# A change to a kernel

A Trainium2 kernel in Tile. Each change is traced through the code before it is run; then its result is given, and at the end why.

## The inputs

From the reference program:

~~~python
D_MODEL = 1024
BATCH = 1
SEQ = 256
DEPTH = 2
POOL_WINDOWS = (2, 4, 8, 16)
POOL_GROUPS = len(POOL_WINDOWS)
POOL_GROUP_DIM = D_MODEL // POOL_GROUPS
POOL_WIDTH = POOL_GROUPS * POOL_GROUP_DIM
ATTN_GROUPS = ((128, 1), (512, 4), (2048, 16))
HEADS_PER_GROUP = 4
N_HEADS = HEADS_PER_GROUP * len(ATTN_GROUPS)
HEAD_DIM = D_MODEL // 8
ATTN_WIDTH = N_HEADS * HEAD_DIM
ATTN_OUT = HEADS_PER_GROUP * HEAD_DIM
Q_BLOCK = 64
NEG_INF = -1e30
N_BUCKETS = 32
MAX_DISTANCE = 1024
D_FF = ((8 * D_MODEL // 3 + 255) // 256) * 256
CONV_WIDTH = 3
EPS = 1e-6
SPLITS = [int(s) for s in np.cumsum([POOL_WIDTH, ATTN_WIDTH, ATTN_WIDTH, ATTN_WIDTH, D_MODEL])]
IN_WIDTH = POOL_WIDTH + 3 * ATTN_WIDTH + 2 * D_MODEL
N_EVEN = (DEPTH + 1) // 2
N_ODD = DEPTH // 2
HGRN_DIM = D_MODEL // 2
HGRN_HEAD_DIM = 128
HGRN_HEADS = HGRN_DIM // HGRN_HEAD_DIM
HGRN_CHUNK = 64
S5_DIM = D_MODEL - HGRN_DIM
S5_GROUP = 16
S5_GROUPS = S5_DIM // S5_GROUP
S5_STATE = 64
S5_DT_MIN = 1e-3
def setup_inputs(seed=0):
    out = dict(first_inputs(seed))
    for name, value in second_inputs(seed + 1).items():
        if name != "x":
            out[name + "_2"] = value
    return out
def setup_inputs(seed=0):
    import zlib
    import numpy as np
    out = dict(_drawn_inputs(seed))
    spreads = {}
    factors = {'pool_scale': 2.943,
     'conv_b': 5.437,
     'norm_mix_g_2': 2.71,
     'norm_ffn_g_2': 2.87,
     'final_norm_g_2': 8.29,
     'hgrn_norm_g_2': 6.321,
     's5_a_re_2': 64.0,
     's5_a_im_2': 32.088,
     's5_log_dt_2': 31.768,
     's5_b_re_2': 43.904,
     's5_b_im_2': 45.08,
     's5_c_re_2': 44.056,
     's5_c_im_2': 44.656,
     's5_b_glu_2': 8.0,
     'mla_q_norm_g_2': 8.0,
     'mla_kv_norm_g_2': 8.0,
     'ffn_conv_b_2': 4.167}
    for name, (base, spread) in spreads.items():
        noise = np.random.default_rng([zlib.crc32(name.encode()), seed]).standard_normal(out[name].shape)
        drawn = base * np.exp(spread * noise) if base else spread * noise
        out[name] = __import__('jax').numpy.asarray(drawn.astype(out[name].dtype))
    for name, factor in factors.items():
        out[name] = (out[name] * factor).astype(out[name].dtype)
    return out
~~~

## The kernel

This version passes the check below. Parts that the changes do not touch are left out, as marked.

~~~python
import math
from contextlib import ExitStack
import numpy as np
import concourse.bass as bass
import concourse.tile as tile
from concourse import mybir
from concourse.masks import make_identity
F32 = mybir.dt.float32
F32R = mybir.dt.float32r
I32 = mybir.dt.int32
AF = mybir.ActivationFunctionType
ALU = mybir.AluOpType
# ... lines 13 to 15 left out
S = 256
D = 1024
FF = 2816
NF = FF // 128
# ... lines 20 to 48 left out
def _t5_buckets(rel):
    n = -rel
    half = 16
# ... lines 52 to 82 left out
def build(tc, A, O, stop=None):
# ... lines 84 to 86 left out
    with es:
        cp = pool(name="cp", bufs=1)
        wp = pool(name="wp", bufs=3)
        ap_ = pool(name="ap", bufs=2)
# ... lines 91 to 94 left out
        sp = stage.enter_context(tc.tile_pool(name="m1", bufs=2))
# ... lines 96 to 102 left out
        ident = cp.tile([128, 128], F32, name="ident")
# ... lines 104 to 113 left out
        nc.scalar.dma_start(out=edge, in_=A["edge"])
        nc.scalar.dma_start(out=cmask, in_=A["cmask"])
        nc.scalar.dma_start(out=freq, in_=A["freq"])
# ... lines 117 to 130 stand in the diff
            nc.tensor.matmul(out, lhsT=a[1], rhs=b[0], start=False, stop=stop)
        def bank(tag="mm"):
            return pp.tile([128, 512], F32, tag=tag, name="ps_" + tag, bufs={"mm": 4, "aux": 3, "sm": 1}[tag])
        def pair(t):
# ... lines 135 to 149 stand in the diff
        class Norm:
            def __init__(self, gain):
                self.g = gain
                self.X = split_pair("x")
                self.acc = ap_.tile([128, 2, S], F32, tag="acc", name="acc", bufs=1)
            def feed(self, k0, n):
                for k in range(k0, k0 + n):
                    nc.scalar.activation(self.X[0][:, k, :], h[:, k, :], AF.Copy, scale=self.g[:, k:k + 1])
                    nc.vector.scalar_tensor_tensor(
                        out=self.X[1][:, k, :], in0=h[:, k, :], scalar=self.g[:, k:k + 1],
                        in1=self.X[0][:, k, :].bitcast(F32), op0=ALU.mult, op1=ALU.subtract)
                self.squares(h, self.acc, k0, n)
# ... lines 162 to 171 left out
            def finish(self, perm=False):
                self.rs = rms_cols(self.acc, D, perm)
                self.rb = spread(self.rs)
        def sums(acc, nh, perm=False):
# ... lines 176 to 182 left out
        def rms_cols(acc, dim, perm=False, nh=2):
# ... lines 184 to 187 left out
            rs = ap_.tile([128, 4], F32, tag="rs", name="rs")
            nc.gpsimd.tensor_tensor(rs[:, :n], ms[:, :n], nhalf[:, :n], op=ALU.pow)
            return rs
        def spread(rs):
# ... lines 192 to 196 left out
            rb = ap_.tile([128, S], F32, tag="rb", name="rb")
# ... lines 198 to 215 left out
        for j in range(4):
            tr = ap_.tile([128, 768], F32, tag="hl", name="tr", bufs=4)
            for dst, row, off, st, n in ((0, j, 1, 2, 256), (256, 4 + j, 511, 1, 128),
                                         (384, 8 + j, 766, 1, 128), (512, j, 0, 2, 256)):
                src = bass.AP(tensor=sc0.tensor, offset=sc0.offset + row * 1024 + off, ap=[[st, 128], [1, n]])
                nc.gpsimd.dma_start(out=tr[:, dst:dst + n], in_=src)
            for a in (0, 384):
# ... lines 223 to 231 stand in the diff
            nc.vector.tensor_tensor(up[:, :, 8:264], ps, bc2(rb), op=ALU.mult)
            cur = up
            for lev, (a, b) in enumerate(((-1, 0), (-1, 1), (-2, 2), (-4, 4))[:gi + 1]):
                mg = (0, 1, 3, 7)[gi] if lev == 0 else ((0, 0, 2, 6)[gi] if lev == 1 else ((0, 0, 0, 4)[gi] if lev == 2 else 0))
                nx = sp.tile([128, 2, 272], F32, tag="pw", name="pw")
                lo, hi = 8 - mg, 264 + mg
                nc.gpsimd.tensor_tensor(nx[:, :, lo:hi], cur[:, :, lo + a:hi + a], cur[:, :, lo + b:hi + b], op=ALU.add)
                cur = nx
            e0 = sum(v - 1 for v in WIN[:gi])
            nl, nr = w // 2, w // 2 - 1
            eb = lambda a, n: edge[:, a:a + n].unsqueeze(1).to_broadcast([128, 2, n])
            nc.gpsimd.tensor_tensor(cur[:, :, 8:8 + nl], cur[:, :, 8:8 + nl], eb(e0, nl), op=ALU.mult)
            if nr:
# ... lines 245 to 252 stand in the diff
        def pool_proj(l, gi, P, po):
            ps = chunkA(A["w_pool"][l, gi], P, nk=2)
            for m in range(2):
                k = 2 * gi + m
                sc = V("pscale_%d" % l, k)
                nc.scalar.activation(po[0][:, k, :], ps[:, m, :], AF.Copy, scale=sc)
                nc.vector.scalar_tensor_tensor(out=po[1][:, k, :], in0=ps[:, m, :], scalar=sc,
                                               in1=po[0][:, k, :].bitcast(F32), op0=ALU.mult, op1=ALU.subtract)
# ... lines 261 to 272 stand in the diff
        par = [lambda t, i=i: t.rearrange("p (k c) -> p c k", c=2)[:, i, :] for i in range(2)]
        ckv = lambda t: t.rearrange("p (c k) -> p c k", c=2)
        kcv = lambda t: t.rearrange("p (k c) -> p c k", c=2)
        def v_group(l, g, X, rs, qkv):
            pss = chunkB([A["w_v"][l, g, c] for c in range(2)], X, nat if g == 0 else par)
            for t in range(2):
                r = rs[:, t:t + 1] if g == 0 else rs[:, 2 + t:3 + t]
# ... lines 280 to 301 left out
        def attention(l, j, qkv, ao):
            base = (j % 2) * 1536
            po = bank("aux")
            for t in range(2):
                T = lambda i: qkv[:, base + i * 256 + t * 128:base + i * 256 + t * 128 + 128]
# ... lines 307 to 325 left out
            nc.scalar.copy(kcv(ao[0][:, j, :]), ckv(po[:, :256]))
            nc.vector.tensor_tensor(kcv(ao[1][:, j, :]), ckv(po[:, :256]), kcv(ao[0][:, j, :].bitcast(F32)),
                                    op=ALU.subtract)
        def gates(l, m, X, rb):
            ps = chunkA(A["w_gate"][l, m], X)
            g = ap_.tile([128, 2, S], F32, tag="gate", name="gate", bufs=3)
            nc.vector.tensor_tensor(g, ps, bc2(rb), op=ALU.mult)
# ... lines 333 to 370 stand in the diff
            v_group(l, 2, X, rs, qkv)
            qk_head(l, 0, X, rb, qkv)
            for j in range(1, 4):
                qk_head(l, j, X, rb, qkv)
                attention(l, j - 1, qkv, ao)
            g = {0: gates(l, 0, X, rb), 1: gates(l, 1, X, rb)}
            attention(l, 3, qkv, ao)
            mg = split_pair("mg")
            for m in range(8):
                merge(l, m, g.pop(m), po, ao, mg)
                if m + 2 < 8:
                    g[m + 2] = gates(l, m + 2, X, rb)
# ... lines 383 to 395 stand in the diff
                a = ag[:, 0, :]
                w = [cw(j)[:, i:i + 1] for j in range(3)]
                j0 = shifts.index(0)
                nc.scalar.activation(c, a, AF.Identity, scale=w[j0], bias=cb[:, i:i + 1])
                for j, sh in enumerate(shifts):
                    if sh < 0:
                        o, s_ = slice(-sh, S), slice(0, S + sh)
                    elif sh > 0:
                        o, s_ = slice(0, S - sh), slice(sh, S)
                    else:
                        continue
                    nc.vector.scalar_tensor_tensor(out=c[:, o], in0=a[:, s_], scalar=w[j], in1=c[:, o],
                                                   op0=ALU.mult, op1=ALU.add)
                nc.scalar.activation(c, c, act)
# ... lines 410 to 424 stand in the diff
            def __init__(self, gf, gm):
                g = ap_.tile([128, 8], F32, tag="gg", name="gg", bufs=1)
# ... lines 427 to 433 stand in the diff
                    t = ap_.tile([128, S], F32, tag="cv", name="hg", bufs=2)
                    nc.gpsimd.tensor_scalar(t, h[:, k, :], self.gf[:, k:k + 1], None, op0=ALU.mult)
                    a = self.acc2[:, k % 2, :]
                    if k < 2:
                        nc.gpsimd.tensor_tensor(a, t, t, op=ALU.mult)
                    else:
                        nc.gpsimd.tensor_tensor(t, t, t, op=ALU.mult)
                        nc.gpsimd.tensor_tensor(a, a, t, op=ALU.add)
            def finish(self):
                r1 = rms_cols(self.acc, D)
                ps = sums(self.acc2, 2)
                r2 = ap_.tile([128, 4], F32, tag="ms", name="r2")
                nc.vector.tensor_tensor(r2[:, 0:2], r1[:, 0:2], r1[:, 0:2], op=ALU.mult)
                nc.vector.tensor_tensor(r2[:, 0:2], r2[:, 0:2], ps[:, 0:2], op=ALU.mult)
                nc.vector.tensor_scalar(r2[:, 0:2], r2[:, 0:2], 1.0 / D, EPS, op0=ALU.mult, op1=ALU.add)
                nc.gpsimd.tensor_tensor(r2[:, 2:4], r2[:, 0:2], nhalf[:, 0:2], op=ALU.pow)
                self.rs = ap_.tile([128, 4], F32, tag="rs", name="rs")
                nc.vector.tensor_tensor(self.rs[:, 0:2], r1[:, 0:2], r2[:, 2:4], op=ALU.mult)
                self.rb = spread(self.rs)
                rb1 = spread(r1)
                for k in range(8):
                    nc.vector.scalar_tensor_tensor(out=h[:, k, :], in0=h[:, k, :], scalar=self.gf[:, k:k + 1],
                                                   in1=rb1, op0=ALU.mult, op1=ALU.mult)
# ... lines 457 to 462 left out
        def cos_sin(cos, sin, th):
            nc.scalar.activation(sin, th, AF.Sin)
            nc.scalar.activation(cos, th, AF.Sin, scale=0.5)
            nc.vector.tensor_tensor(cos, cos, cos, op=ALU.mult)
            nc.vector.tensor_scalar(cos, cos, -2.0, 1.0, op0=ALU.mult, op1=ALU.add)
        class S5:
            def __init__(self):
# ... lines 470 to 479 stand in the diff
                nc.gpsimd.memset(two, 2.0)
                nc.vector.tensor_scalar(ld, ld, 1.0 / math.log(2.0), -160.0, op0=ALU.mult, op1=ALU.max)
                G2(dt, two, ld, op=ALU.pow)
                V2(t0, ar, dt, op=ALU.mult)
                nc.vector.tensor_scalar(t0, t0, 1.0 / math.log(2.0), -160.0, op0=ALU.mult, op1=ALU.max)
                G2(rho, two, t0, op=ALU.pow)
# ... lines 486 to 491 left out
                cs = P[:, 21:37, :].rearrange("p (c k) s -> p c k s", c=2)
# ... lines 493 to 502 left out
                V2(cr, xr, ar, op=ALU.mult)
                V2(t0, xi, ai, op=ALU.mult)
                V2(cr, cr, t0, op=ALU.add)
                V2(cr, cr, den, op=ALU.mult)
                V2(ci, xi, ar, op=ALU.mult)
# ... lines 508 to 567 stand in the diff
            d, lo, half, hg = [t[:, i, :] for i in range(4)]
            nc.vector.tensor_tensor(d, V("lb_0"), V("lb_1"), op=ALU.subtract)
            nc.scalar.activation(d, d, AF.Tanh, scale=0.5)
            nc.vector.tensor_scalar(half, d, -0.25, 0.25, op0=ALU.mult, op1=ALU.add)
            nc.vector.tensor_scalar(lo, d, 0.25, 0.75, op0=ALU.mult, op1=ALU.add)
            nc.vector.tensor_scalar(hg, V("hg"), 0.5, None, op0=ALU.mult)
            return lo, half, hg
        def split(dst, k, src, scale=None, eng=None):
            if scale is None:
                nc.scalar.copy(dst[0][:, k, :], src)
                (eng or nc.gpsimd).tensor_tensor(dst[1][:, k, :], src, dst[0][:, k, :].bitcast(F32), op=ALU.subtract)
            else:
                nc.scalar.activation(dst[0][:, k, :], src, AF.Copy, scale=scale)
# ... lines 581 to 588 stand in the diff
            q, F, P, gs, u = [w1[:, 4 * i:4 * i + 4, :] for i in range(5)]
            o_ = F
            flat = lambda t: t.rearrange("p a b -> p (a b)")
# ... lines 592 to 616 stand in the diff
                nc.scalar.activation(u[:, ut, :], t, AF.Gelu_apprx_tanh)
                split(z, ut, u[:, ut, :])
            def head_in(hd):
                ps = chunkA(A["w_eqf"][hd], X)
                nc.vector.tensor_tensor(q[:, hd, :], ps[:, 0, :], rb, op=ALU.mult)
# ... lines 622 to 627 left out
                for c in range(4):
                    cs = slice(c * 64, c * 64 + 64)
# ... lines 630 to 637 left out
            def head_core(hd):
# ... lines 639 to 641 left out
                st = stt[:, (hd % 2) * 384:(hd % 2) * 384 + 384]
# ... lines 643 to 655 left out
                pd = bank("aux")
# ... lines 657 to 664 left out
                po = bank("aux")
# ... lines 666 to 695 left out
            head_core(3)
            gate(1)
            for i in range(4):
# ... lines 699 to 712 stand in the diff
        def rope_tables():
            pos = ap_.tile([128, S], I32, tag="cv", name="pos", bufs=2)
            nc.scalar.dma_start(out=pos, in_=A["pos"])
            th = ap_.tile([128, 2, S], F32, tag="gate", name="th", bufs=3)
# ... lines 717 to 720 left out
        def rotate(dst, x):
            t = ap_.tile([128, 2, S], F32, tag="gate", name="rt", bufs=3)
            nc.gpsimd.tensor_tensor(t, x, bc2(cs2[:, 1]), op=ALU.mult)
            nc.vector.tensor_tensor(dst, x, bc2(cs2[:, 0]), op=ALU.mult)
# ... lines 725 to 732 stand in the diff
            qr = [w1[:, 16:18, :], w1[:, 18:20, :]]
            kr = w1[:, 20:22, :]
            kraw = w1[:, 22:24, :]
            vv = w2[:, 0:8, :].rearrange("p a b -> p (a b)")
            cq, ckv_ = w2[:, 8:11, :], w2[:, 11:13, :]
            qraw = [w2[:, 14:16, :], w2[:, 16:18, :]]
# ... lines 739 to 741 left out
            dsts = [w2[:, 8:10, :], w2[:, 10:12, :]]
            accq = ap_.tile([128, 2, S], F32, tag="acc", name="accq", bufs=1)
            def low_rank(x, gname, n, dst, dim):
                for k in range(n):
                    split(dst, k, x[:, k, :], scale=V(gname, k))
                a = accq[:, 0, :] if n == 3 else accq[:, 1, :]
                sq = ap_.tile([128, 2, S], F32, tag="sq", name="sq", bufs=1)
                nc.gpsimd.tensor_tensor(a, x[:, 0, :], x[:, 0, :], op=ALU.mult)
                for k in range(1, n):
                    nc.gpsimd.tensor_tensor(sq[:, 0, :], x[:, k, :], x[:, k, :], op=ALU.mult)
# ... lines 752 to 770 stand in the diff
                ps = chunkA(A["w_uq"][c], cq2, nk=3)
                if c < 2:
                    nc.vector.tensor_tensor(qraw[c], ps, bc2(rqb), op=ALU.mult)
                    rotate(qr[c], qraw[c])
                else:
                    nc.vector.tensor_tensor(qn[:, 2 * c - 4:2 * c - 2, :], ps, bc2(rqb), op=ALU.mult)
            qchunk(0)
            qchunk(1)
            for c in range(2):
                pss = chunkB([A["w_uv"][c]], ckv2, nat, nk=2)
                for t in range(2):
                    nc.scalar.activation(vv[:, t * 1024 + c * 512:t * 1024 + c * 512 + 512], pss[t], AF.Copy,
                                         scale=rk[:, t:t + 1])
# ... lines 784 to 787 left out
            def head(hd):
# ... lines 789 to 793 left out
                for t in range(2):
# ... lines 795 to 797 left out
                    for b in range(2):
                        nc.tensor.matmul(ps[:, o:o + n], lhsT=g[r, b, qs], rhs=kr[r, b, 0:n], start=False, stop=b == 1,
                                         tile_position=(32 * i, 0))
# ... lines 801 to 808 left out
                po = bank("aux")
# ... lines 810 to 819 left out
            nn = Norm(V("ffn2_1"))
            project_residual(lambda i: A["w_oo"][i], ao, nn, 1.0)
            return nn
        nm = Norm(V("norm1_0"))
        for i in range(4):
            nm.feed(2 * i, 2)
        for l in range(2):
            nm = mixer(l, nm)
# ... lines 828 to 830 left out
            if l == 0:
                nn = Norm(V("norm1_1"))
            else:
                stage.close()
                sp = stage.enter_context(tc.tile_pool(name="e2", bufs=2))
                s5 = S5()
                lbp = hgrn_params()
# ... lines 838 to 844 stand in the diff
                return
        for l in range(2):
            nm = even_layer(nm, s5, lbp) if l == 0 else odd_layer(nm)
# ... lines 848 to 850 left out
            if l == 0:
                stage.close()
                sp = stage.enter_context(tc.tile_pool(name="o2", bufs=2))
# ... lines 854 to 857 left out
            nn = Norm(V("mix2_1") if l == 0 else V("final2"))
# ... lines 859 to 861 left out
            nm = nn
# ... lines 863 to 865 left out
        nm.finish()
        for i in range(8):
            nc.vector.scalar_tensor_tensor(out=h[:, i, :], in0=h[:, i, :], scalar=V("final2", i), in1=nm.rb,
# ... lines 869 to 877 stand in the diff
    fm = lambda v: v.reshape(-1, 128).T
    vec = np.zeros((128, NVEC), np.float32)
# ... lines 880 to 905 left out
    win = f("w_in")
    q0, k0, v0, gp0, ga0 = 1024, 2560, 4096, 5632, 6656
# ... lines 908 to 910 left out
    up_cols = np.concatenate([np.concatenate([t128(i), FF + t128(i)]) for i in range(NF)])
    both = lambda fn: np.stack([fn(0), fn(1)])
    A["w_u"] = both(lambda l: _tiles(win[l, :, :1024]))
    A["w_qk"] = both(lambda l: _tiles(win[l][:, qk_cols]).reshape(4, 3, 128, 2048))
    tokw = lambda w, nk, n: (w.reshape(w.shape[0] // (128 * nk), nk, 128, w.shape[1] // n, n)
                             .transpose(3, 0, 2, 1, 4).reshape(w.shape[1] // n, w.shape[0] // (128 * nk), 128, nk * n))
# ... lines 917 to 926 stand in the diff
    A["w_eqf"] = _tiles(ew[:, qf_cols])
    A["w_ei"] = tokw(ew[:, 1024:1536], 4, 512)[0]
    A["w_eg"] = _tiles(ew[:, 1536:2048])
    A["w_eu"] = _tiles(ew[:, 2048:2560])
    A["w_glu"] = _tiles(f("s5_w_glu_2")[0])
    A["w_eo"] = _tiles(f("even_w_out_2")[0])
    st = lambda v: v.reshape(16, 128).T
    A["s5_a"] = np.stack([st(f("s5_a_re_2")[0]), st(f("s5_a_im_2")[0]),
                          st(np.repeat(f("s5_log_dt_2")[0][:, None], 64, axis=1))], axis=1)
    def blocks(v):
# ... lines 937 to 940 left out
        return o.reshape(128, 16, 32)
    A["s5_b"] = np.stack([blocks(f("s5_b_re_2")[0]), blocks(f("s5_b_im_2")[0])], axis=1)
    A["s5_c"] = np.stack([blocks(f("s5_c_re_2")[0].transpose(0, 2, 1)),
                          blocks(f("s5_c_im_2")[0].transpose(0, 2, 1))], axis=1)
# ... lines 945 to 951 stand in the diff
    nope = (heads + np.arange(128)[None]).reshape(-1)
    A["w_uq"] = _tiles(f("mla_w_uq_2")[0][:, np.concatenate([x1[0], x2[0], x1[1], x2[1], nope])])
    kvh = np.arange(8)[:, None] * 256
    kcol = (kvh + np.arange(128)[None]).reshape(-1)
    A["w_uk"] = _tiles(f("mla_w_ukv_2")[0][:, kcol])
# ... lines 957 to 968 left out
    A = {k: nc.dram_tensor(k, v.shape, mybir.dt.from_np(v.dtype), kind="ExternalInput").ap() for k, v in arrays.items()}
# ... lines 970 to 975 left out
~~~

## The check

Each version is built for the chip and then run in the instruction-level simulator with its race detector on. The run must end, and the outputs must be finite and agree with the reference within bounds. A version can fail by a data race, a semaphore race, a deadlock, NaN or inf, wrong values, a read of memory that it has not written, or a refusal by the build. The simulator fills memory that was never written with NaN and refuses most reads of bytes that still belong to an earlier tile. Tile gives a tile its slot at its first write; tiles of one tag take their slots in the order in which the code first writes them, while other ready work may be reordered; a deadlock over slots is found when the kernel is built.

## Change 1, to the kernel above

~~~diff
--- before.py
+++ after.py
@@ -117,14 +117,27 @@
         make_identity(nc, ident)
         nc.gpsimd.memset(ones, 1.0)
         nc.gpsimd.memset(nhalf, -0.5)
-        def wload(src, n):
+        class Piece:
+            def __init__(self, raw, c0, n, eng=None):
+                self.c0 = c0
+                self.hi = wp.tile([128, 1024], F32R, tag="whi", name="whi", bufs=4)
+                nc.scalar.copy(self.hi[:, :n], raw[:, c0:c0 + n])
+                self.lo = wp.tile([128, 1024], F32R, tag="wlo", name="wlo", bufs=4)
+                (eng or nc.vector).tensor_tensor(self.lo[:, :n], raw[:, c0:c0 + n], self.hi[:, :n].bitcast(F32),
+                                                 op=ALU.subtract)
+            def at(self, c, n=128):
+                c -= self.c0
+                return self.hi[:, c:c + n], self.lo[:, c:c + n]
+        def fetch(src, n):
             raw = wp.tile([128, 2048], F32, tag="raw", name="raw", bufs=2)
             nc.sync.dma_start(out=raw[:, :n], in_=src)
-            hi = wp.tile([128, 2048], F32R, tag="whi", name="whi", bufs=3)
-            nc.scalar.copy(hi[:, :n], raw[:, :n])
-            lo = wp.tile([128, 2048], F32R, tag="wlo", name="wlo", bufs=3)
-            nc.vector.tensor_tensor(lo[:, :n], raw[:, :n], hi[:, :n].bitcast(F32), op=ALU.subtract)
-            return hi, lo
+            return raw
+        class Chunk:
+            def __init__(self, src, n, eng=None):
+                raw = fetch(src, n)
+                self.p = [Piece(raw, c, min(1024, n - c), eng) for c in range(0, n, 1024)]
+            def at(self, c, n=128):
+                return self.p[c // 1024].at(c, n)
         def mm3(out, a, b, start, stop):
             nc.tensor.matmul(out, lhsT=a[0], rhs=b[0], start=start, stop=False)
             nc.tensor.matmul(out, lhsT=a[0], rhs=b[1], start=False, stop=False)
@@ -135,15 +148,29 @@
             return t.rearrange("p (a b) -> p a b", a=2)
         def bc2(t):
             return t.unsqueeze(1).to_broadcast([128, 2, S])
-        def chunkA(src, X, nk=8, width=256):
-            hi, lo = wload(src, nk * 256)
+        def chunkA(src, X, nk=8):
+            w = Chunk(src, nk * 256)
             ps = bank()
             for m in range(2):
                 for k in range(nk):
-                    s = slice(k * 256 + m * 128, k * 256 + m * 128 + 128)
-                    mm3(ps[:, m * 256:m * 256 + 256], (hi[:, s], lo[:, s]), (X[0][:, k, :], X[1][:, k, :]),
+                    mm3(ps[:, m * 256:m * 256 + 256], w.at((m * nk + k) * 128), (X[0][:, k, :], X[1][:, k, :]),
                         k == 0, k == nk - 1)
             return pair(ps)
+        def chunksA(srcs, X, nk=8, late=2):
+            raws = [fetch(s_, nk * 256) for s_ in srcs]
+            pss = [bank() for _ in srcs]
+            first = [Piece(r, 0, nk * 128) for r in raws]
+            def part(c, m, k0, k1, p):
+                for k in range(k0, k1):
+                    mm3(pss[c][:, m * 256:m * 256 + 256], p.at((m * nk + k) * 128), (X[0][:, k, :], X[1][:, k, :]),
+                        k == 0, k == nk - 1)
+            for c in range(len(srcs)):
+                part(c, 0, 0, nk - late, first[c])
+            for c in range(len(srcs)):
+                part(c, 0, nk - late, nk, first[c])
+            for c in range(len(srcs)):
+                part(c, 1, 0, nk, Piece(raws[c], nk * 128, nk * 128))
+            return [pair(p) for p in pss]
         def split_pair(name, nk=8, dst=None):
             return (ap_.tile([128, nk, S], F32R, tag="hl", name=name + "h", bufs=4),
                     ap_.tile([128, nk, S], F32R, tag="hl", name=name + "l", bufs=4))
@@ -223,9 +250,8 @@
                 ps = bank("aux")
                 nc.tensor.matmul(ps[:, :384], lhsT=flip, rhs=tr[:, a:a + 384], start=True, stop=True)
                 nc.vector.tensor_copy(tabs[:, j, a:a + 384], ps[:, :384])
-        def pool_group(l, gi, X, rb):
+        def pool_group(l, gi, ps, rb):
             w = WIN[gi]
-            ps = chunkA(A["w_u"][l, gi], X)
             up = sp.tile([128, 2, 272], F32, tag="up", name="up")
             nc.gpsimd.memset(up[:, :, 0:8], 0.0)
             nc.gpsimd.memset(up[:, :, 264:272], 0.0)
@@ -245,8 +271,8 @@
                 nc.gpsimd.tensor_tensor(cur[:, :, 264 - nr:264], cur[:, :, 264 - nr:264], eb(e0 + nl, nr), op=ALU.mult)
             nc.vector.scalar_tensor_tensor(out=cur[:, :, 8:264], in0=cur[:, :, 8:264], scalar=1.0 / w,
                                            in1=up[:, :, 8:264], op0=ALU.mult, op1=ALU.subtract)
-            ph = sp.tile([128, 2, S], F32R, tag="plh", name="plh")
-            pl = sp.tile([128, 2, S], F32R, tag="pll", name="pll")
+            ph = sp.tile([128, 2, S], F32R, tag="plh", name="plh", bufs=3)
+            pl = sp.tile([128, 2, S], F32R, tag="pll", name="pll", bufs=3)
             nc.scalar.copy(ph, cur[:, :, 8:264])
             nc.gpsimd.tensor_tensor(pl, cur[:, :, 8:264], ph.bitcast(F32), op=ALU.subtract)
             return ph, pl
@@ -261,12 +287,11 @@
         def chunkB(srcs, X, toks, nk=4, n=512):
             pss = [bank() for _ in toks]
             for c, src in enumerate(srcs):
-                hi, lo = wload(src, nk * n)
-                for t, tok in enumerate(toks):
-                    for k in range(nk):
-                        kk = c * nk + k
-                        mm3(pss[t][:, :n], (tok(X[0][:, kk, :]), tok(X[1][:, kk, :])),
-                            (hi[:, k * n:k * n + n], lo[:, k * n:k * n + n]),
+                w = Chunk(src, nk * n)
+                for k in range(nk):
+                    kk = c * nk + k
+                    for t, tok in enumerate(toks):
+                        mm3(pss[t][:, :n], (tok(X[0][:, kk, :]), tok(X[1][:, kk, :])), w.at(k * n, n),
                             kk == 0, kk == nk * len(srcs) - 1)
             return pss
         nat = [lambda t, i=i: t[:, i * 128:i * 128 + 128] for i in range(2)]
@@ -333,38 +358,38 @@
             nc.scalar.activation(g, g, AF.Tanh, scale=0.5)
             return g
         def merge(l, m, g, po, ao, mg):
-            hi, lo = wload(A["w_ab"][l, m], 1536)
+            w = Chunk(A["w_ab"][l, m], 1536)
             ps = bank()
             for half, src, k0, nk in ((0, po, 0, 8), (1, ao, 8, 4)):
                 for k in range(nk):
-                    s = slice((k0 + k) * 128, (k0 + k) * 128 + 128)
-                    mm3(ps[:, half * 256:half * 256 + 256], (hi[:, s], lo[:, s]), (src[0][:, k, :], src[1][:, k, :]),
+                    mm3(ps[:, half * 256:half * 256 + 256], w.at((k0 + k) * 128), (src[0][:, k, :], src[1][:, k, :]),
                         k == 0, k == nk - 1)
             nc.vector.scalar_tensor_tensor(out=g, in0=g, scalar=1.0, in1=pair(ps), op0=ALU.add, op1=ALU.mult)
             nc.gpsimd.tensor_tensor(g[:, 0, :], g[:, 0, :], g[:, 1, :], op=ALU.add)
             nc.scalar.copy(mg[0][:, m, :], g[:, 0, :])
             nc.gpsimd.tensor_tensor(mg[1][:, m, :], g[:, 0, :], mg[0][:, m, :].bitcast(F32), op=ALU.subtract)
         def project_residual(chunk, X, nm, scale):
+            pss = chunksA([chunk(i) for i in range(3)], X, late=1)
             for i in range(4):
-                ps = chunkA(chunk(i), X)
+                ps = pss[i] if i < 3 else chunkA(chunk(i), X)
                 hs = h[:, 2 * i:2 * i + 2, :]
                 nc.vector.scalar_tensor_tensor(out=hs, in0=ps, scalar=scale, in1=hs, op0=ALU.mult, op1=ALU.add)
                 nm.feed(2 * i, 2)
         def mixer(l, nm):
-            nm.finish(perm=True)
-            X, rb, rs = nm.X, nm.rb, nm.rs
+            X = nm.X
             qkv = ap_.tile([128, 6144], F32, tag="b24", name="qkv")
             br = ap_.tile([128, 2, 12, S], F32R, tag="b24", name="br")
             po = (br[:, 0, :8], br[:, 1, :8])
             ao = (br[:, 0, 8:], br[:, 1, 8:])
             P = {}
-            P[0] = pool_group(l, 0, X, rb)
-            P[1] = pool_group(l, 1, X, rb)
-            pool_proj(l, 0, P[0], po)
-            P[2] = pool_group(l, 2, X, rb)
-            pool_proj(l, 1, P[1], po)
-            P[3] = pool_group(l, 3, X, rb)
-            pool_proj(l, 2, P[2], po)
+            pss = chunksA([A["w_u"][l, i] for i in range(3)], X)
+            nm.finish(perm=True)
+            rb, rs = nm.rb, nm.rs
+            for i in range(3):
+                P[i] = pool_group(l, i, pss[i], rb)
+            P[3] = pool_group(l, 3, chunkA(A["w_u"][l, 3], X), rb)
+            for i in range(3):
+                pool_proj(l, i, P[i], po)
             v_group(l, 0, X, rs, qkv)
             pool_proj(l, 3, P[3], po)
             v_group(l, 1, X, rs, qkv)
@@ -383,13 +408,15 @@
             nn = Norm(V("norm2_%d" % l))
             project_residual(lambda i: A["w_o"][l, i], mg, nn, 0.5)
             return nn
-        def ffn(nm, win, cw, cb, wdown, act, shifts, feed):
+        def ffn(nm, win, cw, cb, wdown, act, shifts, feed, side=None):
+            X = nm.X
+            pss = chunksA([win(i) for i in range(3)], X)
             nm.finish()
-            X, rb = nm.X, nm.rb
+            rb = nm.rb
             ah = ap_.tile([128, NF, S], F32R, tag="b24", name="ah")
             al = ap_.tile([128, NF, S], F32R, tag="b24", name="al")
             for i in range(NF):
-                ps = chunkA(win(i), X)
+                ps = pss[i] if i < 3 else chunkA(win(i), X)
                 ag = ap_.tile([128, 2, S], F32, tag="gate", name="ag", bufs=3)
                 nc.vector.tensor_tensor(ag, ps, bc2(rb), op=ALU.mult)
                 c = ap_.tile([128, S], F32, tag="cv", name="cv", bufs=2)
@@ -410,15 +437,24 @@
                 nc.gpsimd.tensor_tensor(c, c, ag[:, 1, :], op=ALU.mult)
                 nc.scalar.copy(ah[:, i, :], c)
                 nc.gpsimd.tensor_tensor(al[:, i, :], c, ah[:, i, :].bitcast(F32), op=ALU.subtract)
+                for _ in range(2):
+                    next(side or iter(()), None)
             hk = NF // 2
+            pd = {}
+            def down(m, c):
+                w = Chunk(wdown(m, c), hk * 128)
+                if c == 0:
+                    pd[m] = bank()
+                for k in range(hk):
+                    kk = c * hk + k
+                    mm3(pd[m][:, :S], w.at(k * 128), (ah[:, kk, :], al[:, kk, :]), kk == 0, kk == NF - 1)
+            for m in range(3):
+                down(m, 0)
             for m in range(8):
-                ps = bank()
-                for c in range(2):
-                    hi, lo = wload(wdown(m, c), hk * 128)
-                    for k in range(hk):
-                        s = slice(k * 128, k * 128 + 128)
-                        kk = c * hk + k
-                        mm3(ps[:, :S], (hi[:, s], lo[:, s]), (ah[:, kk, :], al[:, kk, :]), kk == 0, kk == NF - 1)
+                if m > 2:
+                    down(m, 0)
+                down(m, 1)
+                ps = pd.pop(m)
                 nc.vector.tensor_tensor(h[:, m, :], ps[:, :S], h[:, m, :], op=ALU.add)
                 feed(m)
         class EdgeNorm(Norm):
@@ -427,7 +463,7 @@
                 nc.vector.tensor_tensor(g, gf, gm, op=ALU.mult)
                 Norm.__init__(self, g)
                 self.gf = gf
-                self.acc2 = sp.tile([128, 2, S], F32, tag="t3", name="acc2")
+                self.acc2 = sp.tile([128, 2, S], F32, tag="acc2", name="acc2", bufs=1)
             def feed(self, k0, n):
                 Norm.feed(self, k0, n)
                 for k in range(k0, k0 + n):
@@ -470,10 +506,11 @@
                 P = sp.tile([128, 37, 16], F32, name="s5p", bufs=1)
                 self.P = P
                 nc.scalar.dma_start(out=P[:, 0:3, :], in_=A["s5_a"])
-                self.C = sp.tile([128, 2, 16, 32], F32, name="s5c", bufs=1)
-                nc.scalar.dma_start(out=self.C, in_=A["s5_c"])
-                nc.gpsimd.tensor_scalar(self.C[:, 1], self.C[:, 1], -1.0, None, op0=ALU.mult)
-                Bm = sp.tile([128, 2, 16, 32], F32, tag="E", name="s5b", bufs=1)
+                self.C = sp.tile([128, 3, 16, 32], F32, name="s5c", bufs=1)
+                nc.scalar.dma_start(out=self.C[:, 0:2], in_=A["s5_c"])
+                nc.gpsimd.tensor_scalar(self.C[:, 2], self.C[:, 1], -1.0, None, op0=ALU.mult)
+                self.E = sp.tile([128, 2, 16, S], F32, name="E", bufs=1)
+                Bm = self.E[:, :, :, S - 32:]
                 nc.scalar.dma_start(out=Bm, in_=A["s5_b"])
                 ar, ai, ld, dt, rho, t0, t1, xr, xi, den, cr, ci, two = [P[:, i, :] for i in range(13)]
                 V2, G2 = nc.vector.tensor_tensor, nc.gpsimd.tensor_tensor
@@ -508,60 +545,67 @@
                 V2(t1, xr, ai, op=ALU.mult)
                 V2(ci, ci, t1, op=ALU.subtract)
                 V2(ci, ci, den, op=ALU.mult)
-                bb = sp.tile([128, 2, 16, 32], F32, tag="zz", name="bb", bufs=1)
-                tm = sp.tile([128, 16, 32], F32, tag="t1", name="tm")
+                bb = [sp.tile([128, 16, 32], F32, tag="t%d" % c, name="bb", bufs=1) for c in range(2)]
+                tm = self.E[:, 0, :, S - 96:S - 64]
                 x = lambda c: c.unsqueeze(2).to_broadcast([128, 16, 32])
-                G2(bb[:, 0], Bm[:, 0], x(cr), op=ALU.mult)
+                G2(bb[0], Bm[:, 0], x(cr), op=ALU.mult)
                 G2(tm, Bm[:, 1], x(ci), op=ALU.mult)
-                G2(bb[:, 0], bb[:, 0], tm, op=ALU.subtract)
-                G2(bb[:, 1], Bm[:, 1], x(cr), op=ALU.mult)
+                G2(bb[0], bb[0], tm, op=ALU.subtract)
+                G2(bb[1], Bm[:, 1], x(cr), op=ALU.mult)
                 G2(tm, Bm[:, 0], x(ci), op=ALU.mult)
-                G2(bb[:, 1], bb[:, 1], tm, op=ALU.add)
+                G2(bb[1], bb[1], tm, op=ALU.add)
                 self.B = sp.tile([128, 2, 4, 128], F32, name="s5bt", bufs=1)
                 for c in range(2):
                     ps = bank("aux")
                     for ut in range(4):
-                        nc.tensor.transpose(ps[:, ut * 128:ut * 128 + 128],
-                                            bb[:, c, 4 * ut:4 * ut + 4, :].rearrange("p a b -> p (a b)"), ident)
+                        nc.tensor.transpose(ps[:, ut * 128:ut * 128 + 128], bb[c][:, 4 * ut:4 * ut + 4, :].rearrange("p a b -> p (a b)"),
+                                            ident)
                     nc.vector.tensor_copy(self.B[:, c].rearrange("p a b -> p (a b)"), ps)
-            def turn(self, ut, E, t):
+            def turn(self):
+                E = self.E
                 nc.gpsimd.memset(E[:, 0, :, 0:1], 1.0)
                 nc.gpsimd.memset(E[:, 1, :, 0:1], 0.0)
                 for k in range(8):
                     n = 2 ** k
-                    b = lambda c: self.cs[:, c, k, 4 * ut:4 * ut + 4].unsqueeze(2).to_broadcast([128, 4, n])
+                    for s_ in range(0, 16, 4):
+                        q = slice(s_, s_ + 4)
+                        b = lambda c: self.cs[:, c, k, q].unsqueeze(2).to_broadcast([128, 4, n])
+                        t = [sp.tile([128, 4, 128], F32, tag="t%d" % c, name="t", bufs=1)[:, :, :n] for c in range(2)]
+                        for c in range(2):
+                            nc.gpsimd.tensor_tensor(E[:, c, q, n:2 * n], E[:, c, q, 0:n], b(0), op=ALU.mult)
+                            nc.gpsimd.tensor_tensor(t[c], E[:, c, q, 0:n], b(1), op=ALU.mult)
+                        nc.gpsimd.tensor_tensor(E[:, 0, q, n:2 * n], E[:, 0, q, n:2 * n], t[1], op=ALU.add)
+                        nc.gpsimd.tensor_tensor(E[:, 1, q, n:2 * n], E[:, 1, q, n:2 * n], t[0], op=ALU.subtract)
+                        yield
+            def run(self, ut, u, room):
+                py = bank("aux")
+                for i0 in (0, 2):
+                    pw = [bank("aux"), bank("aux")]
                     for c in range(2):
-                        nc.gpsimd.tensor_tensor(E[:, c, :, n:2 * n], E[:, c, :, 0:n], b(0), op=ALU.mult)
-                        nc.gpsimd.tensor_tensor(t[:, c, :, :n], E[:, c, :, 0:n], b(1), op=ALU.mult)
-                    nc.gpsimd.tensor_tensor(E[:, 0, :, n:2 * n], E[:, 0, :, n:2 * n], t[:, 1, :, :n], op=ALU.subtract)
-                    nc.gpsimd.tensor_tensor(E[:, 1, :, n:2 * n], E[:, 1, :, n:2 * n], t[:, 0, :, :n], op=ALU.add)
-                return E
-            def run(self, ut, E, u):
-                py = bank("aux")
-                for i in range(4):
-                    st = 4 * ut + i
-                    r = slice(32 * i, 32 * i + 32)
-                    pw = bank("aux")
-                    for c in range(2):
-                        nc.tensor.matmul(pw[:, c * S:c * S + S], lhsT=self.B[r, c, ut, :], rhs=u[r, :],
-                                         start=True, stop=True, tile_position=(32 * i, 0))
-                    e = lambda c: bc2(E[:, c, i, :])
-                    t1 = sp.tile([128, 2, S], F32, tag="t1", name="t1")
-                    t2 = sp.tile([128, 2, S], F32, tag="t3", name="t3")
-                    nc.vector.tensor_tensor(t1, pair(pw), e(0), op=ALU.mult)
-                    nc.vector.tensor_tensor(t2, pair(pw), e(1), op=ALU.mult)
-                    nc.gpsimd.tensor_tensor(t1[:, 0], t1[:, 0], t2[:, 1], op=ALU.add)
-                    nc.gpsimd.tensor_tensor(t1[:, 1], t1[:, 1], t2[:, 0], op=ALU.subtract)
-                    rho = self.rho[:, st:st + 1].to_broadcast([128, S])
-                    for c in range(2):
-                        nc.vector.tensor_tensor_scan(t1[:, c], rho, t1[:, c], initial=0.0, op0=ALU.mult, op1=ALU.add)
-                    nc.vector.tensor_tensor(t2, t1, e(1), op=ALU.mult)
-                    nc.gpsimd.tensor_tensor(t1, t1, e(0), op=ALU.mult)
-                    nc.gpsimd.tensor_tensor(t1[:, 0], t1[:, 0], t2[:, 1], op=ALU.subtract)
-                    nc.vector.tensor_tensor(t1[:, 1], t1[:, 1], t2[:, 0], op=ALU.add)
-                    for c in range(2):
-                        nc.tensor.matmul(py[r, :S], lhsT=self.C[:, c, st, :], rhs=t1[:, c],
-                                         start=c == 0, stop=c == 1, tile_position=(0, 32 * i))
+                        for i in (i0, i0 + 1):
+                            r = slice(32 * i, 32 * i + 32)
+                            nc.tensor.matmul(pw[i - i0][:, c * S:c * S + S], lhsT=self.B[r, c, ut, :], rhs=u[r, :],
+                                             start=True, stop=True, tile_position=(32 * i, 0))
+                    T = []
+                    for i in (i0, i0 + 1):
+                        st = 4 * ut + i
+                        e = lambda c: bc2(self.E[:, c, st, :])
+                        t1, t2 = room(st)
+                        T.append((t1, t2))
+                        nc.vector.tensor_tensor(t1, pair(pw[i - i0]), e(0), op=ALU.mult)
+                        nc.vector.tensor_tensor(t2, pair(pw[i - i0]), e(1), op=ALU.mult)
+                        nc.gpsimd.tensor_tensor(t1[:, 0], t1[:, 0], t2[:, 1], op=ALU.subtract)
+                        nc.gpsimd.tensor_tensor(t1[:, 1], t1[:, 1], t2[:, 0], op=ALU.add)
+                        rho = self.rho[:, st:st + 1].to_broadcast([128, S])
+                        for c in range(2):
+                            nc.vector.tensor_tensor_scan(t1[:, c], rho, t1[:, c], initial=0.0, op0=ALU.mult, op1=ALU.add)
+                        nc.vector.tensor_tensor(t2, t1, e(1), op=ALU.mult)
+                        nc.gpsimd.tensor_tensor(t1, t1, e(0), op=ALU.mult)
+                    for n, (c, which, half) in enumerate(((0, 1, 1), (1, 1, 0), (0, 0, 0), (2, 0, 1))):
+                        for i in (i0, i0 + 1):
+                            nc.tensor.matmul(py[32 * i:32 * i + 32, :S], lhsT=self.C[:, c, 4 * ut + i, :],
+                                             rhs=T[i - i0][which][:, half], start=n == 0, stop=n == 3,
+                                             tile_position=(0, 32 * i))
                 return py
         def hgrn_params():
             t = sp.tile([128, 4, 4], F32, name="lbp", bufs=1)
@@ -581,8 +625,7 @@
                 nc.vector.scalar_tensor_tensor(out=dst[1][:, k, :], in0=src, scalar=scale,
                                                in1=dst[0][:, k, :].bitcast(F32), op0=ALU.mult, op1=ALU.subtract)
         def even_layer(nm, s5, lbp):
-            nm.finish()
-            X, rb, rs = nm.X, nm.rb, nm.rs
+            X = nm.X
             lo, half, hg = lbp
             w1 = ap_.tile([128, 24, S], F32, tag="b24", name="w1")
             w2 = ap_.tile([128, 24, S], F32, tag="b24", name="w2")
@@ -592,25 +635,21 @@
             iv = flat(w1[:, 20:24, :])
             K, kst = w2[:, 0:2, :], w2[:, 2:4, :]
             kT, att, stt = flat(w2[:, 4:7, :]), flat(w2[:, 7:9, :]), flat(w2[:, 9:12, :])
-            Eb = [w2[:, 12:20, :].rearrange("p (c a) b -> p c a b", c=2),
-                  sp.tile([128, 2, 4, S], F32, tag="E", name="E", bufs=1)]
-            tmp = flat(w2[:, 20:24, :]).rearrange("p (c a b) -> p c a b", c=2, a=4)
+            rooms = [[w2[:, 12 + 4 * i + 2 * c:14 + 4 * i + 2 * c, :] for c in range(2)] for i in range(3)]
+            room = lambda st: rooms[st % 3]
             nc.gpsimd.memset(w2[:, 4:9, :], 0.0)
-            for i in range(2):
-                s5.turn(i, Eb[i], tmp)
+            pss = chunksA([A["w_eu"][c] for c in range(2)], X)
+            nm.finish()
+            rb, rs = nm.rb, nm.rs
             for c in range(2):
-                ps = chunkA(A["w_eu"][c], X)
-                nc.vector.tensor_tensor(u[:, 2 * c:2 * c + 2, :], ps, bc2(rb), op=ALU.mult)
+                nc.vector.tensor_tensor(u[:, 2 * c:2 * c + 2, :], pss[c], bc2(rb), op=ALU.mult)
             pss = chunkB([A["w_ei"][c] for c in range(2)], X, nat)
             for t in range(2):
                 nc.scalar.activation(iv[:, t * 512:t * 512 + 512], pss[t], AF.Copy, scale=rs[:, t:t + 1])
-            zz = sp.tile([128, 2, 4, S], F32R, tag="zz", name="zz", bufs=1)
-            z = (zz[:, 0], zz[:, 1])
             yc = split_pair("yc")
+            z = (yc[0][:, 4:8], yc[1][:, 4:8])
             def s5_tile(ut):
-                py = s5.run(ut, Eb[ut % 2], u[:, ut, :])
-                if ut + 2 < 4:
-                    s5.turn(ut + 2, Eb[ut % 2], tmp)
+                py = s5.run(ut, u[:, ut, :], room)
                 t = ap_.tile([128, S], F32, tag="cv", name="y5", bufs=2)
                 nc.vector.scalar_tensor_tensor(out=t, in0=u[:, ut, :], scalar=V("s5d", ut), in1=py[:, :S],
                                                op0=ALU.mult, op1=ALU.add)
@@ -699,14 +738,12 @@
                 head_out(i)
             bg = sp.tile([128, 4], F32, name="bg", bufs=1)
             nc.vector.tensor_scalar(bg, V("bglu"), 0.5, None, op0=ALU.mult)
-            for c in range(2):
-                ps = chunkA(A["w_glu"][c], z, nk=4)
-                for m in range(2):
-                    k = 2 * c + m
-                    t = ap_.tile([128, S], F32, tag="cv", name="gl", bufs=2)
-                    nc.scalar.activation(t, ps[:, m, :], AF.Tanh, scale=0.5, bias=bg[:, k:k + 1])
-                    nc.vector.scalar_tensor_tensor(out=t, in0=t, scalar=1.0, in1=u[:, k, :], op0=ALU.add, op1=ALU.mult)
-                    split(yc, 4 + k, t, scale=0.5)
+            pss = [chunkA(A["w_glu"][c], z, nk=4) for c in range(2)]
+            for k in range(4):
+                t = ap_.tile([128, S], F32, tag="cv", name="gl", bufs=2)
+                nc.scalar.activation(t, pss[k // 2][:, k % 2, :], AF.Tanh, scale=0.5, bias=bg[:, k:k + 1])
+                nc.vector.scalar_tensor_tensor(out=t, in0=t, scalar=1.0, in1=u[:, k, :], op0=ALU.add, op1=ALU.mult)
+                split(yc, 4 + k, t, scale=0.5)
             nn = Norm(V("ffn2_0"))
             project_residual(lambda i: A["w_eo"][i], yc, nn, 1.0)
             return nn
@@ -725,8 +762,7 @@
             nc.gpsimd.tensor_tensor(dst[:, 0], dst[:, 0], t[:, 1], op=ALU.subtract)
             nc.gpsimd.tensor_tensor(dst[:, 1], dst[:, 1], t[:, 0], op=ALU.add)
         def odd_layer(nm):
-            nm.finish()
-            X, rb, rs = nm.X, nm.rb, nm.rs
+            X = nm.X
             w1 = ap_.tile([128, 24, S], F32, tag="b24", name="w1")
             w2 = ap_.tile([128, 24, S], F32, tag="b24", name="w2")
             qn, kn = w1[:, 0:8, :], w1[:, 8:16, :]
@@ -752,19 +788,20 @@
                     nc.gpsimd.tensor_tensor(a, a, sq[:, 0, :], op=ALU.add)
                 r = rms_cols(a.unsqueeze(1), dim, nh=1)
                 return r, spread(r)
+            pss = chunksA([A["w_oin"][c] for c in range(3)], X)
+            nm.finish()
+            rb, rs = nm.rb, nm.rs
             for c in range(2):
-                ps = chunkA(A["w_oin"][c], X)
-                nc.vector.tensor_tensor(dsts[c], ps, bc2(rb), op=ALU.mult)
+                nc.vector.tensor_tensor(dsts[c], pss[c], bc2(rb), op=ALU.mult)
             rq, rqb = low_rank(cq, "qg", 3, cq2, 384)
-            ps = chunkA(A["w_oin"][2], X)
+            ps = pss[2]
             nc.vector.tensor_tensor(ckv_[:, 1, :], ps[:, 0, :], rb, op=ALU.mult)
             nc.vector.tensor_tensor(kraw[:, 0, :], ps[:, 1, :], rb, op=ALU.mult)
             rk, rkb = low_rank(ckv_, "kvg", 2, ckv2, 256)
-            hi, lo = wload(A["w_or"], 1024)
+            w = Chunk(A["w_or"], 1024)
             ps = bank()
             for k in range(8):
-                s = slice(k * 128, k * 128 + 128)
-                mm3(ps[:, :S], (hi[:, s], lo[:, s]), (X[0][:, k, :], X[1][:, k, :]), k == 0, k == 7)
+                mm3(ps[:, :S], w.at(k * 128), (X[0][:, k, :], X[1][:, k, :]), k == 0, k == 7)
             nc.vector.tensor_tensor(kraw[:, 1, :], ps[:, :S], rb, op=ALU.mult)
             rotate(kr, kraw)
             def qchunk(c):
@@ -838,7 +875,7 @@
                 nn = EdgeNorm(V("normf"), V("mix2_0"))
             ffn(nm, lambda i: A["w_up"][l, i], lambda j: V("cw_%d_%d" % (l, j)), V("cb_%d" % l),
                 lambda m, c: A["w_down"][l, m, c], AF.Gelu_apprx_tanh, (-1, 0, 1),
-                lambda m: nn.feed(m, 1))
+                lambda m: nn.feed(m, 1), side=s5.turn() if l else None)
             nm = nn
             tap("hf%d" % l, h)
             if stop == "f%d" % l:
@@ -869,9 +906,9 @@
                                            op0=ALU.mult, op1=ALU.mult)
             if i % 2:
                 nc.sync.dma_start(out=O["out"][:, i - 1:i + 1, :], in_=h[:, i - 1:i + 1, :])
-def _tiles(w, widths=256):
+def _tiles(w, n=2):
     K, M = w.shape
-    return w.reshape(K // 128, 128, M // widths, widths).transpose(2, 1, 0, 3).reshape(M // widths, 128, -1)
+    return w.reshape(K // 128, 128, M // (128 * n), n, 128).transpose(2, 1, 3, 0, 4).reshape(M // (128 * n), 128, -1)
 def prepare(inp):
     f = lambda n: np.asarray(inp[n])
     A = dict(_shape_constants())
@@ -917,10 +954,10 @@
     A["w_v"] = both(lambda l: tokw(win[l][:, v0:v0 + 1536], 4, 512))
     A["w_gate"] = both(lambda l: _tiles(win[l][:, gate_cols]))
     A["w_pool"] = both(lambda l: np.concatenate([_tiles(f("w_pool")[l, g]) for g in range(4)]))
-    A["w_ab"] = both(lambda l: np.concatenate([_tiles(f("w_a")[l], 128), _tiles(f("w_b")[l], 128)], axis=2))
+    A["w_ab"] = both(lambda l: np.concatenate([_tiles(f("w_a")[l], 1), _tiles(f("w_b")[l], 1)], axis=2))
     A["w_o"] = both(lambda l: _tiles(f("w_o")[l]))
     A["w_up"] = both(lambda l: _tiles(f("w_up")[l][:, up_cols]))
-    down = lambda w: _tiles(w, 128).reshape(8, 128, 2, 11 * 128).transpose(0, 2, 1, 3)
+    down = lambda w: _tiles(w, 1).reshape(8, 128, 2, 11 * 128).transpose(0, 2, 1, 3)
     A["w_down"] = both(lambda l: down(f("w_down")[l]))
     ew = f("even_w_in_2")[0]
     qf_cols = np.concatenate([np.concatenate([t128(i), 512 + t128(i)]) for i in range(4)])
@@ -945,7 +982,7 @@
     ow = f("odd_w_in_2")[0]
     rep = lambda c: np.tile(c, 4)
     A["w_oin"] = _tiles(ow[:, np.concatenate([np.arange(640), rep(640 + np.arange(32))])])
-    A["w_or"] = _tiles(ow[:, rep(672 + np.arange(32))], 128)[0]
+    A["w_or"] = _tiles(ow[:, rep(672 + np.arange(32))], 1)[0]
     heads = np.arange(8)[:, None] * 192
     x1 = (heads + 128 + np.arange(32)[None]).reshape(2, 128)
     x2 = (heads + 160 + np.arange(32)[None]).reshape(2, 128)
~~~

### Trace

Step 1, the hunks in order.
- `wload` goes. `Piece` (tags "whi" and "wlo", [128, 1024] F32R, bufs=4 each), `fetch` (tag "raw", [128, 2048] F32, bufs=2, unchanged context) and `Chunk` come.
- `chunkA` indexes weights as (m * nk + k) * 128. `chunksA` is new: up to three raws, three "mm" banks, pieces split in halves.
- `pool_group` takes a ready ps; "plh" and "pll" become bufs=3.
- `chunkB` has k outside and t inside.
- `merge`, `project_residual`, `mixer` and `ffn` use the new helpers; `ffn` gets `side` and `down`.
- `acc2` gets its own tag, bufs=1.
- S5: C has three planes, E is [128, 2, 16, S], Bm and tm lie inside E, `bb` uses tags t0/t1, `turn` is a generator, `run` works in pairs.
- `even_layer`: rooms in w2, z inside yc, glu in two banks. `odd_layer`: three w_oin chunks up front.
- Host: `_tiles` puts the column block before the K block.

Step 2, weight layout. `_tiles` reshapes to (K/128, 128, M/256, 2, 128) and transposes (2, 1, 3, 0, 4): per tile, partition p holds block m, then k, then 128 columns. The offset of (m, k) is (m * nk + k) * 128, as in `w.at`. With m=1, k=7, nk=8: 1920, piece 1, local 896, end 1024. For w_down, 11 * 128 = 1408 splits into 1024 and 384; k=8 starts at 1024 exactly. `merge` has 1536 = 1024 + 512. In `chunkB`, k * 512 never straddles 1024. All indices agree.

Step 3, `Piece` operands. ScalarE copies fp32 raw to hi, VectorE subtracts into lo; all are in SBUF. For c0=1024 the subtraction `c -= self.c0` matches the local columns. In `chunksA` with nk=8 the first piece covers 0..1023 and the second starts at 1024; `p.at((8 + k) * 128)` gives local k * 128. Correct.

Step 4, slots in `chunksA` with three sources. The first use is in `mixer(0, nm)`: `pss = chunksA([A["w_u"][l, i] for i in range(3)], X)`. Call the raws R0, R1, R2, and the pieces F0, F1, F2 and then S0, S1, S2.
The code order is:
- `raws = [fetch(s_, nk * 256) for s_ in srcs]`: DMA writes R0, R1, R2.
- `first = [Piece(r, 0, nk * 128) for r in raws]`: F0, F1, F2 written.
- the m=0 matmuls over F0, F1, F2.
- `Piece(raws[c], nk * 128, nk * 128)`: S0 reads R0, S1 reads R1, S2 reads R2.
The "raw" tag has `bufs=2`. R0 takes one slot and R1 the other. R2's first write needs a slot freed by R0 or R1.

Step 5, can R0 be freed before R2 is written? A release depends on all accessors of the tile. The accessors of R0 are its DMA, F0's copy and subtract, and S0's copy and subtract, so R0 is free only after S0. R1 likewise needs S1.

Step 6, can S0 run before R2 exists? "whi" has four slots: F0 and F1 take two, so by count S0 could take a third while two stand empty. By order it cannot: tiles of one tag are first written in the order in which the code writes them, and F2's hi is written in the code before S0's hi. F2's hi write is `nc.scalar.copy(self.hi[:, :n], raw[:, c0:c0 + n])` with raw = R2, so it needs R2's DMA. The chain is:
R2's DMA waits for R0 or R1 to be released; that waits for S0 or S1; S0's "whi" write comes after F2's; F2 waits for R2's DMA. The chain closes on itself.

Step 7, does anything break the cycle? Freeing "whi" slots does not matter, since the block is order, not count. Reordering of other ready work does not help, because every route to freeing a raw slot goes through S0 or S1, both later "whi" tiles than F2. Earlier raws of the tag cannot supply a third slot, since there are two in all. In the old code `wload` read each raw fully before the next fetch's copies were written, so two slots sufficed. The case of two sources (`w_eu`) fits two slots; three sources do not. All of `mixer`, `ffn`, `project_residual` and `odd_layer` pass three.

Step 8, PSUM. `chunksA` holds three of four "mm" banks; `mixer` then takes the fourth by `chunkA`. In a bank, m=0 finishes its twenty-four matmuls before m=1 starts, so the clear of written bits cuts no open group. `down` opens m=0, 1, 2 and closes m=0 before m=3 opens; at most three are open. In `run`, py and two pw are the three "aux" banks. The pair of interleaved py groups lies on different 32-partition quadrants, and the Trainium skill, "PSUM — Partial Sum Buffer", says groups in different quadrants of one bank are independent.

Step 9, S5 signs. The recurrence now adds t[1] to the real part and subtracts t[0] from the imaginary part, so E = (cos, -sin). The forward turn is real w0*e0 - w1*e1, imaginary w1*e0 + w0*e1: the same rotation as before. Back: C0*(h0*e0 + h1*e1) - C1*(h1*e0 - h0*e1). The four terms (0, t2, 1), (1, t2, 0), (0, t1, 0), (2, t1, 1) with plane 2 = -C1 give exactly that.

Step 10, `turn` coverage. It yields 8 * 4 = 32 times; `ffn` calls next 22 * 2 = 44 times at l=1, so E is complete, columns 0..255. Bm sits in columns 224..255 and tm in 160..191, and both are read before the doubling at n=128 overwrites them, an overlap that Tile tracks. t is [128, 4, 128], 2 KiB, as is bb.

Step 11, z in yc. Both glu chunks are issued before `split(yc, 4 + k, ...)`, so the overwrite waits on their reads. The rooms cover w2 planes 12..23, three sets of four; K, kT, att and stt end at plane 11.

Step 12, weighing. The arithmetic, layout and banks hold. The slot cycle of steps 4 to 7 occurs at the first three-source `chunksA`, in layer 0's `mixer`, and does not depend on the schedule. It would be met while the kernel is built, before any value is simulated. The forecast is a deadlock over the "raw" slots.

Verdict before the run: it deadlocks (chance of passing: 6 in 100).

### Result

The version deadlocked.

~~~text
DeadlockException: Deadlock detected!
Tile up_410 (needed by I-411, InstMemset from kernel.py::256) is waiting for a slot of tag 'up' (without tag= or offset=, a tile's tag is its name) of pool 'm1' (bufs=2); all of that tag's slots are held by up_383, up_395.
Tile raw_189 (needed by I-190, InstDMACopy from kernel.py::133) is waiting for a slot of tag 'raw' (without tag= or offset=, a tile's tag is its name) of pool 'wp' (bufs=2); all of that tag's slots are held by raw_185, raw_187.
If the tiles on a line above must be live at the same time, raise bufs= for their tag or give some of them another tag.
  line 1008, in kernel: with tile.TileContext(nc) as tc:
~~~

## Trying a fix

Steps 4 to 7 found this fault. `raw_185`, `raw_187` and `raw_189` are R0, R1 and R2 in tag `raw`, `bufs=2`. The `up_410` line is downstream: `up_383` needs the blocked sums. One 4 KiB raw per `Piece` cures every three-source call.

~~~diff
--- before.py
+++ after.py
@@ -122,7 +122,8 @@
                 self.c0 = c0
                 self.hi = wp.tile([128, 1024], F32R, tag="whi", name="whi", bufs=4)
-                nc.scalar.copy(self.hi[:, :n], raw[:, c0:c0 + n])
+                part = fetch(raw[:, c0:c0 + n], n)
+                nc.scalar.copy(self.hi[:, :n], part[:, :n])
                 self.lo = wp.tile([128, 1024], F32R, tag="wlo", name="wlo", bufs=4)
-                (eng or nc.vector).tensor_tensor(self.lo[:, :n], raw[:, c0:c0 + n], self.hi[:, :n].bitcast(F32),
+                (eng or nc.vector).tensor_tensor(self.lo[:, :n], part[:, :n], self.hi[:, :n].bitcast(F32),
                                                  op=ALU.subtract)
             def at(self, c, n=128):
@@ -130,11 +131,10 @@
                 return self.hi[:, c:c + n], self.lo[:, c:c + n]
         def fetch(src, n):
-            raw = wp.tile([128, 2048], F32, tag="raw", name="raw", bufs=2)
+            raw = wp.tile([128, 1024], F32, tag="raw", name="raw", bufs=4)
             nc.sync.dma_start(out=raw[:, :n], in_=src)
             return raw
         class Chunk:
             def __init__(self, src, n, eng=None):
-                raw = fetch(src, n)
-                self.p = [Piece(raw, c, min(1024, n - c), eng) for c in range(0, n, 1024)]
+                self.p = [Piece(src, c, min(1024, n - c), eng) for c in range(0, n, 1024)]
             def at(self, c, n=128):
                 return self.p[c // 1024].at(c, n)
@@ -158,7 +158,6 @@
             return pair(ps)
         def chunksA(srcs, X, nk=8, late=2):
-            raws = [fetch(s_, nk * 256) for s_ in srcs]
             pss = [bank() for _ in srcs]
-            first = [Piece(r, 0, nk * 128) for r in raws]
+            first = [Piece(s_, 0, nk * 128) for s_ in srcs]
             def part(c, m, k0, k1, p):
                 for k in range(k0, k1):
@@ -170,5 +169,5 @@
                 part(c, 0, nk - late, nk, first[c])
             for c in range(len(srcs)):
-                part(c, 1, 0, nk, Piece(raws[c], nk * 128, nk * 128))
+                part(c, 1, 0, nk, Piece(srcs[c], nk * 128, nk * 128))
             return [pair(p) for p in pss]
         def split_pair(name, nk=8, dst=None):
~~~

Each raw's readers are now one `Piece`'s copy and subtraction, so no raw waits for a later `whi` tile. Four slots of 4 KiB keep the tag at 16 KiB, and the columns reaching each matmul are unchanged. The fourth `plh` and `pll` wait for `pool_proj(l, 0)`, written later; that work can run ahead, its own slots being free of the wait. Remaining risks are space in pool `e2`, whose `E` takes 32 KiB, and a left-out user of the old helpers. Chance of passing: 77 in 100.

The patched version passed the check.

The pass confirms that the slot cycle is gone and that nothing hidden behind it fails the check; the patched version was not run on a chip. The patch cures the fault: each raw is freed by its own piece. It gives up the single whole-source DMA, now up to two smaller ones per source, and keeps the early three-source sums. Raising `bufs` of "raw" to 3 would be another place to mend; whether its extra 8 KiB fits was not tried.

## Why change 1 failed

The deciding rule, from the check's text, is that tiles of one tag are first written in code order. Before the change `wload` took one source at a time and wrote its only "whi" and "wlo" tiles from it, so a raw's last reader never stood behind a tile that needed a later raw. The `up` line is a follower: the multiply into `up[:, :, 8:264]` needs banks whose m=1 matmuls never get their weights.

The trace in hindsight. The forecast was right. Steps 4 to 7 decided it, and the message confirms the raw part; the "whi" link is read from the code. The trace did not foresee the `up` line, which follows from the unfinished banks. The failing version was never simulated, so its result left layout, S5 signs, PSUM groups and the reuse of `yc` unsettled. The patched version keeps those lines and passed, which supports steps 2, 3 and 8 to 11 as far as the check reaches. The trace named no second fault, and none showed.

To carry over. When a change fetches several tiles of one tag before their last readers, compare the number fetched with `bufs`, then check whether the last reader of every held slot waits, directly or through a chain, for the blocked fetch. Here each does so by writing a tile of another tag that stands, in code order, behind a tile depending on that fetch.
